# A change to a kernel

A Trainium2 kernel in Tile. Each change is traced through the code before it is run; then its result is given, and at the end why.

## The inputs

From the reference program:

~~~python
D_MODEL = 1024
BATCH = 1
SEQ = 512
DEPTH = 1
DEC_BATCH = 8
DEC_SEQ = 8
PAST_LEN = 2048
PAGE_SIZE = 128
HEAD_DIM = 64
FOX_HEADS = 8
FOX_KV_HEADS = 2
FOX_REP = FOX_HEADS // FOX_KV_HEADS
NSA_HEADS = 8
NSA_GROUPS = 2
NSA_REP = NSA_HEADS // NSA_GROUPS
CMP_STRIDE = 16
CMP_BLOCK = 2 * CMP_STRIDE
CMP_HIDDEN = 2 * HEAD_DIM
SEL_BLOCK = 64
N_SELECT = 16
WINDOW = 512
Q_BLOCK = 128
D_FF = 4 * D_MODEL
RMS_EPS = 1e-6
FORCE_BONUS = 1.0e4
FOX_QW = FOX_HEADS * HEAD_DIM
FOX_KVW = FOX_KV_HEADS * HEAD_DIM
NSA_QW = NSA_HEADS * HEAD_DIM
NSA_KVW = NSA_GROUPS * HEAD_DIM
IN_SPLITS = (FOX_QW, FOX_KVW, FOX_KVW, FOX_HEADS, NSA_QW, 6 * NSA_KVW, 3 * NSA_HEADS, 2 * D_MODEL)
IN_COLS = sum(IN_SPLITS)
IN_OFFSETS = tuple(int(o) for o in np.cumsum(IN_SPLITS)[:-1])
kernel_name = 'fox_nsa_gated_hybrid_step'
~~~

The reference program's inputs, by name, type and shape:

~~~text
x_prompt: float32 [1, 512, 1024]
x_sample: float32 [8, 8, 1024]
cache_fox_kv: float32 [1, 160, 128, 2, 2, 64]
cache_fox_logf: float32 [1, 160, 128, 8]
cache_nsa_kv: float32 [1, 160, 128, 4, 2, 64]
state_win_kv: float32 [1, 8, 512, 2, 2, 64]
page_table: int32 [8, 16]
c_prompt: float32 [1, 1024]
c_sample: float32 [8, 1024]
norm1_g: float32 [1, 1024]
norm2_g: float32 [1, 1024]
w_ada: float32 [1, 1024, 6144]
b_ada: float32 [1, 6144]
w_in: float32 [1, 1024, 4128]
b_fox_f: float32 [1, 8]
fox_qn_g: float32 [1, 64]
fox_kn_g: float32 [1, 64]
nsa_qn_g: float32 [1, 64]
nsa_kn_cmp_g: float32 [1, 64]
nsa_kn_slc_g: float32 [1, 64]
nsa_kn_win_g: float32 [1, 64]
cmp_pos_k: float32 [1, 32, 64]
cmp_w1_k: float32 [1, 2048, 128]
cmp_w2_k: float32 [1, 128, 64]
cmp_pos_v: float32 [1, 32, 64]
cmp_w1_v: float32 [1, 2048, 128]
cmp_w2_v: float32 [1, 128, 64]
w_br_fox: float32 [1, 512, 1024]
w_br_nsa: float32 [1, 512, 1024]
w_out: float32 [1, 1024, 1024]
w_up: float32 [1, 1024, 4096]
w_down: float32 [1, 4096, 1024]
~~~

## The kernel

This version passes the check below. Parts that the changes do not touch are left out, as marked.

~~~python
from contextlib import ExitStack, nullcontext
import concourse.bass as bass
import concourse.tile as tile
from concourse import mybir
F32 = mybir.dt.float32
F32R = mybir.dt.float32r
BF16 = mybir.dt.bfloat16
I32 = mybir.dt.int32
AF = mybir.ActivationFunctionType
OP = mybir.AluOpType
AX = mybir.AxisListType
P = 128
D = 1024
NK = D // P
SEQ = 512
NB = 8
NS = 64
NT = SEQ + NS
HALF = NT // 2
TOK = 2080
# ... lines 21 to 27 left out
TILES = [(0, 128), (128, 128), (256, 128), (384, 128), (512, 64)]
def dram(ap, offset, pattern):
    return bass.AP(tensor=ap.tensor, offset=ap.offset + offset, ap=pattern)
def three(a, b):
    return ((a[0], b[0]), (a[1], b[0]), (a[0], b[1]))
class Step:
# ... lines 34 to 39 stand in the diff
        self.keep = self.pool("keep", self.top)
        self.ps = self.top.enter_context(tc.tile_pool(name="ps", bufs=1, space=bass.MemoryType.PSUM))
        self.small = self.pool("small", self.top, bufs=2)
    def pool(self, name, ctx, bufs=1, **kw):
        return ctx.enter_context(self.tc.tile_pool(name=name, bufs=bufs, reuse_waits="tile", **kw))
    def bank(self, tag, bufs, name):
        return self.ps.tile([P, 512], F32, tag=tag, bufs=bufs, name=name)
    def trb(self, name):
        return self.bank("tr", 2, name)
    def mmb(self, name):
        return self.bank("mm", 4, name)
# ... lines 51 to 60 stand in the diff
        if op1 is None:
            self.nc.vector.tensor_scalar(out, a, s1, s2, op0=op0, **kw)
        else:
            self.nc.vector.tensor_scalar(out, a, s1, s2, op0=op0, op1=op1, **kw)
    def stt(self, out, a, s, b, op0, op1):
        self.nc.vector.scalar_tensor_tensor(out, a, s, b, op0=op0, op1=op1)
    def act(self, out, in_, f=AF.Copy, **kw):
        self.nc.scalar.activation(out, in_, f, **kw)
    def cp(self, out, in_):
        self.nc.vector.tensor_copy(out, in_)
# ... lines 71 to 76 left out
    def iota(self, out, pattern, base=0, mult=0):
        self.nc.gpsimd.iota(out, pattern=pattern, base=base, channel_multiplier=mult,
                            allow_small_or_imprecise_dtypes=True)
    def split(self, h, l, x, eng=None):
        self.act(h, x)
        (eng or self.nc.vector).tensor_tensor(l, x, h.bitcast(F32), op=OP.subtract)
# ... lines 83 to 98 left out
    def gather(self, out, rows, idx):
        self.nc.gpsimd.indirect_dma_start(out=out, out_offset=None, in_=rows,
                                          in_offset=bass.IndirectOffsetOnAxis(ap=idx, axis=0))
    def by_page(self, b, pieces):
        nc = self.nc
        for p in range(16):
            with self.tc.issue_after(self.paged[-16]) if len(self.paged) >= 16 else nullcontext():
                n = nc.sync.value_load(self.ptp[0:1, 16 * b + p:16 * b + p + 1], min_val=0, max_val=NPHYS - 1)
                page = self.I["cache_nsa_kv"][0, bass.ds(n, 1)].rearrange("o (q c) e g d -> (o q) c (e g d)", q=8)
                for t, cs, es in pieces:
                    ins = nc.sync.dma_start(t[8 * p:8 * p + 8], page[:, cs, es])
                self.paged.append(ins.ins)
    def stream(self, pool, src, shape, tag, uid, raws=2, bufs=2, parts=2):
        nc = self.nc
        wh = pool.tile(shape, F32R, tag=tag + "h", bufs=bufs, name=f"{tag}h{uid}")
        wl = pool.tile(shape, F32R, tag=tag + "l", bufs=bufs, name=f"{tag}l{uid}")
        n = shape[1] // parts
        for i in range(parts):
            s = slice(n * i, n * i + n)
            raw = pool.tile([P, n] + shape[2:], F32, tag=tag + "r", bufs=raws, name=f"{tag}r{uid}_{i}")
            for sl, a in src(s):
                nc.sync.dma_start(raw[sl], a)
            self.split(wh[:, s], wl[:, s], raw)
        return wh, wl
    @staticmethod
# ... lines 124 to 182 stand in the diff
        field("p31", [(OP.bitwise_and, 31)])
        field("g_row", [(OP.bitwise_and, 63), (OP.arith_shift_right, 5)])
        h_row = field("h_row", [(OP.bitwise_and, 63), (OP.arith_shift_right, 3)])
        sl = c("slope_i", [P, 1], I32)
# ... lines 187 to 219 stand in the diff
        nc.scalar.dma_start(c("bfox", [P, 8]), dram(I["b_fox_f"], 0, [[0, P], [1, 8]]))
# ... lines 221 to 229 stand in the diff
        nc.vector.memset(self.cT, 0.0)
        bc = self.trb("bc")
        for k in range(NK):
            self.tr(bc[:, 16 * k:16 * k + 9], c9t[:, P * k:P * k + P])
        self.ts(self.cT[:, :, 0:9], bc[:, 0:128].rearrange("p (k r) -> p k r", r=16)[:, :, 0:9], 0.5, None, OP.mult)
    def ada_load(self, ch, w):
        self.nc.sync.dma_start(w, self.I["w_ada"][0, :, 256 * ch:256 * ch + 256].rearrange("(k p) e -> p k e", p=P))
    def ada(self, ch, w, part, s):
        nc, cT, modT = self.nc, self.cT, self.modT
        pb = self.mmb(f"ada{ch}")
        for k in range(NK):
            j = k % 4
            self.mm(pb[32 * j:32 * j + 32, 0:256], cT[:, k, :], w[:, k, :], k < 4, k >= 4)
        self.copy(part, pb[:, 0:256])
        tb = self.trb(f"adat{ch}")
        for j in range(2):
            self.tr(tb[:, P * j:P * j + P], part[:, P * j:P * j + P])
# ... lines 247 to 257 stand in the diff
            e = ch % 2
            w = a[:, 2048 * e:2048 * e + 2048].rearrange("p (k c) -> p k c", k=NK)
            self.ada_load(ch, w)
# ... lines 261 to 297 stand in the diff
                for i in range(4):
# ... lines 299 to 305 stand in the diff
            self.tr(tb[:, P * kv:P * kv + P], part[:, P * kv:P * kv + P])
        self.nc.vector.tensor_reduce(self.cmpb, tb[:, 0:256].rearrange("p (k i r) -> p k r i", k=2, i=4)[:, :, 0, :],
                                     axis=AX.X, op=OP.add)
    def silu2(self, pool, hb, W, bias, tag, uid):
        xb = pool.tile([P, W], F32, tag=tag + "x", name=f"{tag}x{uid}")
        self.act(xb, hb, AF.Identity, bias=bias)
        th = pool.tile([P, W], F32, tag=tag + "t", bufs=2, name=f"{tag}t{uid}")
        self.act(th, xb, AF.Tanh, scale=0.5)
        self.stt(th, th, 1.0, xb, OP.add, OP.mult)
        return th
    def rms_cols(self, pool, ob, n, G, tag, uid):
        ov = ob[:n, 0:64 * G].rearrange("p (g d) -> p g d", d=64)
        sq = pool.tile([P, G, 64], F32, tag=tag + "q", name=f"{tag}q{uid}")
        self.act(sq[:n], ov, AF.Square)
        ss = self.small.tile([P, G], F32, tag=tag + "s", name=f"{tag}s{uid}")
        self.nc.vector.tensor_reduce(ss[:n], sq[:n], axis=AX.X, op=OP.add)
        rs = self.small.tile([P, G], F32, tag=tag + "r", name=f"{tag}r{uid}")
        self.rsqrt(rs[:n], ss[:n], 1.0 / 64)
# ... lines 324 to 386 stand in the diff
            cur, nxt = sc[i % 2], sc[(i + 1) % 2]
            self.tt(fl(nxt, 0, 16 - sh), fl(cur, 0, 16 - sh), fl(cur, sh, 16), OP.add)
            self.cp(fl(nxt, 16 - sh, 16), fl(cur, 16 - sh, 16))
        cur = sc[0]
        tot = pa.tile([P, NB, 8], F32, name="tot")
        self.cp(tot, cur[:, :, 0, :])
        xb = self.mmb("xsuf")
        self.mm(xb[:, 0:64], triS, tot.rearrange("p b h -> p (b h)"), True, True)
# ... lines 395 to 404 stand in the diff
        for h in range(2):
            tb = self.trb(f"nt{n}_{i}{h}")
# ... lines 407 to 419 stand in the diff
            self.tt(s, s, coef[:, k, 1:9, None].to_broadcast([P, NB, 8]), OP.mult)
            self.tt(s, s, shift[:, k, 1:9, None].to_broadcast([P, NB, 8]), OP.add)
    def split_rows(self, hf, hH, hL):
        for k in range(NK):
            self.split(hH[:, k], hL[:, k], hf[:, k])
    def split_pack(self, h2, x, eng=None):
        self.act(h2[:, 0:NT], x)
        for o, n, i in ((NT + NS, SEQ, 0), (NT, NS, SEQ)):
            (eng or self.nc.vector).tensor_tensor(h2[:, o:o + n], x[:, i:i + n], h2[:, i:i + n].bitcast(F32),
                                                  op=OP.subtract)
# ... lines 430 to 432 left out
    def rows_mm(self, pb, i, n, terms, c0=0):
        if i < 4:
            h, l = slice(P * i, P * i + P), slice(NT + NS + P * i, NT + NS + P * i + P)
            todo = [(a[:, s], w) for a, (wh, wl) in terms for s, w in ((h, wh), (l, wh), (h, wl))]
        else:
            todo = [(a[:, SEQ:SEQ + P], w) for a, ws in terms for w in ws]
        for c, (a, w) in enumerate(todo):
            self.mm(pb[:, 0:n], a, w, c == 0, c == len(todo) - 1)
    def zc(self, c0, n):
# ... lines 442 to 452 stand in the diff
                o = TOK + 2208 + 264 * (ci % 2)
                self.fold(self.zv(i, c0, n), pb[:, 0:n], self.r1[:NS, o:o + n])
    def head_norm(self, pz, uid, c0, nh, gain=None):
        nc = self.nc
        ss = self.small.tile([P, 5, nh], F32, tag=f"hss{nh}", name=f"hss{uid}")
        rs = self.small.tile([P, 5, nh], F32, tag=f"hrs{nh}", name=f"hrs{uid}")
        nc.vector.memset(ss[64:128, 4, :], 1.0)
        for i, (t0, m) in enumerate(TILES):
            if pz is None:
                sq = self.r1[:, TOK + 1056 + 512 * (i % 2):TOK + 1056 + 512 * (i % 2) + 64 * nh].rearrange(
                    "p (h d) -> p h d", d=64)
            else:
                sq = pz.tile([P, nh, 64], F32, tag="zsq", bufs=2, name=f"zsq{uid}{i}")
# ... lines 466 to 492 left out
        lf = lf3.rearrange("p i h -> p (i h)")
# ... lines 494 to 510 left out
    def sample_q(self, bd, c0, gi):
        self.nc.vector.memset(bd, 0.0)
        tb = self.trb(f"sq{gi}")
        for p in range(4):
            self.tr(tb[:, NS * p:NS * p + NS], self.zS[:, c0 + P * p:c0 + P * p + P])
        for g in range(2):
            for r in range(4):
                e, q = r % 2, 2 * g + r // 2
                self.act(bd[64 * g:64 * g + 64, :, g, r, :],
                         tb[64 * e:64 * e + 64, NS * q:NS * q + NS].rearrange("p (b t) -> p b t", t=8),
                         scale=self.gcol[64 * e:64 * e + 64, gi:gi + 1])
    def sample_kv(self):
        tb = self.trb("skn")
# ... lines 524 to 533 left out
        for kv in range(2):
# ... lines 535 to 544 left out
    def cmp_prompt_b(self, pk, pc):
        hb = self.mmb("phid")
        for jj in range(4):
            ws = []
            for n_ in "kv":
                w1 = pk.tile([P, 4, P], F32, tag="w1", bufs=4, name=f"pw1{n_}{jj}")
                self.nc.sync.dma_start(w1, self.I[f"cmp_w1_{n_}"][0, 512 * jj:512 * jj + 512].rearrange(
                    "(j p) h -> p j h", p=P))
                ws.append(w1)
            for i in range(4):
                n = 4 * jj + i
                for kv in range(2):
                    self.mm(hb[64 * kv:64 * kv + 64, 0:P], self.pxT[kv][:, n % 8, n // 8:n // 8 + 64], ws[kv][:, i, :],
                            n == 0, n == 15)
        self.phs = self.r1[:, TOK + 2080:TOK + 2208]
        self.copy(self.phs, hb[:, 0:P])
# ... lines 561 to 573 stand in the diff
    def cmp_prompt_e(self, pc):
        tb = self.trb("pkct")
        self.tr(tb[:, 0:32], self.pkn[:32].rearrange("p g d -> p (g d)"))
        kt = pc.tile([P, 32], F32, name="pkt")
        self.act(kt, tb[:, 0:32], scale=self.gcol[:, 2:3])
        for g in range(2):
            lo = slice(64 * g, 64 * g + 64)
            hi = slice(64 - 64 * g, 128 - 64 * g)
# ... lines 582 to 590 left out
    def prompt_attention(self, pk, pn, pp):
# ... lines 592 to 594 left out
        self.iota(cpos, [[16, 32]], base=31)
# ... lines 596 to 607 left out
        for br, r in [(br, r) for r in range(4) for br in ("slc", "win")] + [("fox", r) for r in range(4)]:
# ... lines 609 to 623 left out
            E = [None, None]
# ... lines 625 to 638 left out
                self.oT = self.keep.tile([P, 8, NT], F32, tag="r1", bufs=1, name="oT")
# ... lines 640 to 654 left out
    def kstack(self, pp, br, c0, tag="kst"):
        tb = self.trb(f"kt{br}")
# ... lines 657 to 670 left out
    def qstack(self, pp, which, c0, gi, rp, early=False):
# ... lines 672 to 697 left out
    def scores(self, pp, br, r, g, q, kst, row):
# ... lines 699 to 701 left out
        E = pp.tile([P, 1280], F32, tag="S", bufs=4, name=f"S{u}")
# ... lines 703 to 726 left out
        for ks in ((0,), (1,), (2, 3)):
# ... lines 728 to 746 left out
        ob = self.ob
# ... lines 748 to 780 left out
        tb = self.trb(f"ct{r}")
# ... lines 782 to 800 left out
        self.iota(cpos, [[16, 127]], base=31 - 2048)
        rc = s1.tile([P, 127], F32, name="rc")
        self.ts(rc, cpos, slope, None, OP.mult)
        pb = self.mmb("csc")
# ... lines 805 to 808 left out
        pc = s1.tile([P, 4, P], F32, name="pc")
# ... lines 810 to 819 left out
        tb = self.trb("cpt")
# ... lines 821 to 831 left out
        pb = self.mmb("imp")
# ... lines 833 to 864 left out
        pb = self.mmb("selx")
# ... lines 866 to 875 left out
        pb = self.mmb("gts")
# ... lines 877 to 888 left out
        pb = self.mmb("cumn")
# ... lines 890 to 892 left out
        tb = self.trb("ncnt")
# ... lines 894 to 939 left out
        self.iota(ramp, [[4, 4], [1, 4], [16, P]], base=-2048)
# ... lines 941 to 959 left out
        for hf in range(2):
# ... lines 961 to 972 left out
        nc, small = self.nc, self.small
# ... lines 974 to 1015 left out
        tb = self.trb(f"wk{b}")
# ... lines 1017 to 1020 left out
        pb = self.mmb(f"sn{b}")
# ... lines 1022 to 1027 left out
        pb = self.mmb(f"sw{b}")
# ... lines 1029 to 1053 left out
        ob = self.so
# ... lines 1055 to 1066 left out
        tb = self.trb(f"spw{b}")
# ... lines 1068 to 1087 left out
        nc, I = self.nc, self.I
# ... lines 1089 to 1131 left out
        for hf in range(2):
# ... lines 1133 to 1142 left out
        nc, I = self.nc, self.I
# ... lines 1144 to 1160 left out
    def mlp(self, pf, hH, hL, x2, acc):
        nc, I, O = self.nc, self.I, self.O
# ... lines 1163 to 1183 left out
        for blk in range(NBLK):
            us = up(blk)
            wd = []
            for q in range(2):
                v = I["w_down"][0, 512 * blk + 256 * q:512 * blk + 256 * q + 256, :].rearrange("(k p) c -> p k c", p=P)
                w = self.stream(pf, lambda s, v=v: [((slice(None),), v[:, s])], [P, 2, D], "wd", f"{blk}{q}",
                                raws=3, bufs=2)
                wd += [(w[0][:, k], w[1][:, k]) for k in range(2)]
            for i, (t0, m) in enumerate(TILES):
                for hf in range(2):
                    cs = slice(512 * hf, 512 * hf + 512)
# ... lines 1195 to 1209 left out
    def run(self):
        nc, I, O, keep = self.nc, self.I, self.O, self.keep
        self.modT = keep.tile([P, 48, 9], F32, name="modT")
        self.gate = keep.tile([P, 5, 24], F32, name="gate")
        self.logf = keep.tile([P, 5, 8], F32, name="logf")
        octx = ExitStack()
        op = self.pool("op", octx)
        self.kcT = op.tile([P, NB, P], F32, name="kcT")
        self.vc = op.tile([P, NB, P], F32, name="vc")
        self.Dt = op.tile([P, NB, 16, 8], F32, name="Dt")
        self.bdF = op.tile([P, NB, 2, 4, 8], F32, name="bdF")
        self.bdN = op.tile([P, NB, 2, 4, 8], F32, name="bdN")
        self.knT = op.tile([P, 3, NS], F32, name="knT")
# ... lines 1223 to 1265 stand in the diff
        self.r1 = keep.tile([P, 5 * D], F32, tag="r1", bufs=1, name="r1w")
        self.zS = self.r1[:NS, 0:TOK]
# ... lines 1268 to 1280 stand in the diff
            self.ada_later()
            self.cmp_prompt_a(pk, pc)
            self.project(pw, 2, 1816, 264, h2)
            self.ada_later()
            self.head_norm(None, "sk", C_SK, 2, 1)
            self.cmp_prompt_b(pk, pc)
            self.project(pw, 3, 512, 264, h2)
# ... lines 1288 to 1307 left out
            self.kslc = self.kstack(pk, "slc", C_SK, "w1")
            self.qnsa = self.qstack(pk, "nsa", C_NQ, 1, 0, early=True)
            self.project(pw, 7, 256, 256, h2)
            self.ada_later()
        with ExitStack() as c:
            pn = self.pool("pn", c)
            pp = self.pp = self.pool("pp", c)
            self.prompt_attention(pk, pn, pp)
        kctx.close()
# ... lines 1317 to 1323 stand in the diff
                self.sample_prepare(sq, s1)
            sp = self.pool("sp", c)
            self.sample_attention(sp)
        octx.close()
        mctx = ExitStack()
        pm = self.pool("pm", mctx)
        mix2 = pm.tile([P, NK, 2 * NT], F32R, name="mix2")
        with ExitStack() as c:
            pq = self.pool("pq", c)
            hH = pq.tile([P, NK, NT], F32R, name="hH2")
# ... lines 1334 to 1336 left out
        x2 = keep.tile([P, 5, D], F32, tag="r1", bufs=1, name="x2")
        hf = keep.tile([P, NK, NT], F32, tag="r2", bufs=1, name="hf2")
# ... lines 1339 to 1352 left out
    def x_rows(self, i):
        t0, m = TILES[i]
        return self.I["x_prompt"][0, t0:t0 + m] if i < 4 else self.I["x_sample"].rearrange("b t d -> (b t) d")
# ... lines 1356 to 1369 left out
def kernel(**inputs):
# ... lines 1371 to 1374 left out
    arrays, I, O = {}, {}, {}
    for name in INS:
        a = np.ascontiguousarray(inputs[name])
        arrays[f"in_{name}"] = a
        I[name] = nc.dram_tensor(f"in_{name}", a.shape, mybir.dt.from_np(a.dtype), kind="ExternalInput").ap()
    for name, shape in OUTS:
        O[name] = nc.dram_tensor(f"out_{name}", shape, F32, kind="ExternalOutput").ap()
# ... lines 1382 to 1385 left out
~~~

## The check

Each version is built for the chip and then run in the instruction-level simulator with its race detector on. The run must end, and the outputs must be finite and agree with the reference within bounds. A version can fail by a data race, a semaphore race, a deadlock, NaN or inf, wrong values, a read of memory that it has not written, or a refusal by the build. The simulator fills memory that was never written with NaN and refuses most reads of bytes that still belong to an earlier tile. Tile gives a tile its slot at its first write; tiles of one tag take their slots in the order in which the code first writes them, while other ready work may be reordered; a deadlock over slots is found when the kernel is built.

## Change 1, to the kernel above

~~~diff
--- before.py
+++ after.py
@@ -34,6 +34,7 @@
     def __init__(self, tc, I, O):
         self.tc, self.nc, self.I, self.O = tc, tc.nc, I, O
         self.turn = 0
+        self.chain = None
         self.paged = []
         self.top = ExitStack()
         self.const = self.pool("const", self.top)
@@ -51,10 +52,16 @@
     def accb(self, name):
         return self.bank("acc", 2, name)
     def mm(self, out, a, b, start, stop):
-        self.nc.tensor.matmul(out, a, b, start=start, stop=stop, skip_group_check=True)
+        self.link(self.nc.tensor.matmul(out, a, b, start=start, stop=stop, skip_group_check=True))
     def tr(self, out, in_):
         n = in_.shape[0]
-        self.nc.tensor.transpose(out, in_, self.identF[:n, :n])
+        self.link(self.nc.tensor.transpose(out, in_, self.identF[:n, :n]))
+    def link(self, ins):
+        if self.chain:
+            self.tc.add_manual_dep(ins.ins, self.chain, mybir.DependencyInfo(
+                mybir.DependencyClass.NoSync, mybir.DependencyReason.DATA), reason="order")
+        if self.chain is not None:
+            self.chain = ins.ins.name
     def tt(self, out, a, b, op):
         self.nc.vector.tensor_tensor(out, a, b, op=op)
     def ts(self, out, a, s1, s2, op0, op1=None, **kw):
@@ -124,59 +131,74 @@
     def cols(w, c0, n):
         v = w[0, :, c0:c0 + n].rearrange("(k p) c -> p k c", p=P)
         return lambda s: [((slice(None),), v[:, s])]
-    def constants(self, pa, pd):
-        nc, I, const, small = self.nc, self.I, self.const, self.small
-        ts, cp = self.ts, self.cp
-        def c(name, shape, dt=F32):
-            t = const.tile(shape, dt, name=name)
-            setattr(self, name, t)
-            return t
-        pt = c("pt", [P, NB], I32)
-        ptr = pa.tile([16, NB], I32, name="ptr")
+    def const_tile(self, name, shape, dt=F32):
+        t = self.const.tile(shape, dt, name=name)
+        setattr(self, name, t)
+        return t
+    def field(self, name, ops):
+        t = self.const.tile([P, 1], I32, name=name + "_i")
+        src = self.pidx
+        for op, v in ops:
+            self.ts(t, src, v, None, op)
+            src = t
+        self.cp(self.const_tile(name, [P, 1]), src)
+        return t
+    def page_rows(self, pe):
+        nc, I, ts, cp, c = self.nc, self.I, self.ts, self.cp, self.const_tile
+        ptr = pe.tile([16, NB], I32, name="ptr")
         nc.sync.dma_start(ptr, dram(I["page_table"], 0, [[1, 16], [16, NB]]))
-        self.c9 = pd.tile([9, D], F32, tag="ro", bufs=4, name="c9")
-        nc.sync.dma_start(self.c9[0:1], I["c_prompt"])
-        nc.sync.dma_start(self.c9[1:9], I["c_sample"])
-        self.cmp_raw(pa)
         nc.sync.dma_start(c("ptp", [1, P], I32), I["page_table"].rearrange("b n -> (b n)")[None, :])
-        pidx = c("pidx", [P, 1], I32)
-        nc.gpsimd.iota(pidx, pattern=[[0, 1]], base=0, channel_multiplier=1)
-        pgi = pa.tile([16, P], I32, name="pgi")
+        pgi = pe.tile([16, P], I32, name="pgi")
         nc.gpsimd.iota(pgi, pattern=[[1, 16], [0, 8]], base=0, channel_multiplier=-1)
-        pgs = pa.tile([16, P], F32, name="pgs")
+        nc.gpsimd.iota(c("pidx", [P, 1], I32), pattern=[[0, 1]], base=0, channel_multiplier=1)
+        nc.gpsimd.iota(c("jp", [P, P], I32), pattern=[[1, P]], base=0, channel_multiplier=-1)
+        pgs = pe.tile([16, P], F32, name="pgs")
         ts(pgs, pgi, 0.0, None, OP.is_equal)
-        ptf = pa.tile([16, NB], F32, name="ptf")
+        self.field("t_row", [(OP.bitwise_and, 7)])
+        ptf = pe.tile([16, NB], F32, name="ptf")
         cp(ptf, ptr)
         b0 = self.trb("b0")
         self.mm(b0[:, 0:NB], pgs, ptf, True, True)
-        cp(pt, b0[:, 0:NB])
-        jp = c("jp", [P, P], I32)
-        nc.gpsimd.iota(jp, pattern=[[1, P]], base=0, channel_multiplier=-1)
-        def field(name, ops):
-            t = const.tile([P, 1], I32, name=name + "_i")
-            src = pidx
-            for op, v in ops:
-                ts(t, src, v, None, op)
-                src = t
-            f = c(name, [P, 1])
-            cp(f, src)
-            return t
-        field("t_row", [(OP.bitwise_and, 7)])
+        cp(c("pt", [P, NB], I32), b0[:, 0:NB])
         self.ck_idx = c("ck_idx", [P, NB], I32)
-        ts(self.ck_idx, pt, 8.0, self.t_row, OP.mult, OP.add)
+        ts(self.ck_idx, self.pt, 8.0, self.t_row, OP.mult, OP.add)
         self.tok_idx = c("tok_idx", [P, 2, 16, NB], I32)
-        for h in range(2):
-            for j in range(16):
-                ts(self.tok_idx[:, h, j, :], self.ck_idx, 32.0, float(2 * j + h), OP.mult, OP.add)
+        for j in range(16):
+            ts(self.tok_idx[:, 0, j, :], self.ck_idx, 32.0, float(2 * j), OP.mult, OP.add)
+        ts(c("identF", [P, P]), self.jp, 0.0, None, OP.is_equal)
+        self.nsa_rows = I["cache_nsa_kv"].rearrange("o n t (h e) g d -> (o n t h) (e g d)", h=2)
+        self.fox_rows = I["cache_fox_kv"].rearrange("o n (q t) e g d -> (o n q) (t e g d)", q=32)
+        self.lf_rows = I["cache_fox_logf"].rearrange("o n (q t) h -> (o n q) (t h)", q=8)
+    def constants(self):
+        nc, I, ts, cp, c = self.nc, self.I, self.ts, self.cp, self.const_tile
+        gains = c("gains", [8, P])
+        pos = c("pos", [32, P])
+        chan = c("chan", [64, P])
+        for i, n in enumerate("kv"):
+            nc.scalar.dma_start(pos[16 * i:16 * i + 16], I[f"cmp_pos_{n}"].rearrange("o (j c) d -> (o j) (c d)", c=2))
+        nc.scalar.dma_start(chan[0:48], I["b_ada"].rearrange("o (j p) -> (o j) p", p=P))
+        nc.scalar.dma_start(chan[48:56], I["norm1_g"].rearrange("o (j p) -> (o j) p", p=P))
+        nc.scalar.dma_start(chan[56:64], I["norm2_g"].rearrange("o (j p) -> (o j) p", p=P))
+        for i, n in enumerate(["fox_qn_g", "nsa_qn_g", "nsa_kn_cmp_g"]):
+            nc.scalar.dma_start(gains[i:i + 1].rearrange("o (a d) -> o a d", a=2),
+                                dram(I[n], 0, [[64, 1], [0, 2], [1, 64]]))
+        b1 = self.trb("b1")
+        self.tr(b1[:, 72:104], pos)
+        self.tr(b1[:, 8:72], chan)
+        self.tr(b1[:, 0:3], gains[0:3])
+        cp(c("posT", [P, 32]), b1[:, 72:104])
+        cp(c("chT", [P, 64]), b1[:, 8:72])
+        gcol = c("gcol", [P, 3])
+        ts(gcol[:, 0:2], b1[:, 0:2], 0.125, None, OP.mult)
+        cp(gcol[:, 2:3], b1[:, 2:3])
+    def late_constants(self):
+        nc, I, ts, c, jp, field = self.nc, self.I, self.ts, self.const_tile, self.jp, self.field
+        for j in range(16):
+            ts(self.tok_idx[:, 1, j, :], self.ck_idx, 32.0, float(2 * j + 1), OP.mult, OP.add)
         self.q_idx = c("q_idx", [P, 4, NB], I32)
         for h in range(4):
             ts(self.q_idx[:, h, :], self.ck_idx, 4.0, float(h), OP.mult, OP.add)
-        self.nsa_rows = I["cache_nsa_kv"].rearrange("o n t (h e) g d -> (o n t h) (e g d)", h=2)
-        self.fox_rows = I["cache_fox_kv"].rearrange("o n (q t) e g d -> (o n q) (t e g d)", q=32)
-        self.lf_rows = I["cache_fox_logf"].rearrange("o n (q t) h -> (o n q) (t h)", q=8)
-        ts(c("identF", [P, P]), jp, 0.0, None, OP.is_equal)
-        ones = c("ones", [P, P])
-        nc.vector.memset(ones, 1.0)
+        nc.vector.memset(c("ones", [P, P]), 1.0)
         field("prow", [])
         field("p_hi", [(OP.arith_shift_right, 3)])
         field("p63", [(OP.bitwise_and, 63)])
@@ -187,33 +209,6 @@
         ts(sl, h_row, -1.0, 126.0, OP.mult, OP.add)
         ts(sl, sl, 23, None, OP.logical_shift_left)
         self.slope = sl.bitcast(F32)
-        gains = c("gains", [8, P])
-        for i, n in enumerate(["fox_qn_g", "nsa_qn_g", "nsa_kn_cmp_g"]):
-            nc.scalar.dma_start(gains[i:i + 1].rearrange("o (a d) -> o a d", a=2),
-                              dram(I[n], 0, [[64, 1], [0, 2], [1, 64]]))
-        pos = c("pos", [32, P])
-        for i, n in enumerate("kv"):
-            nc.scalar.dma_start(pos[16 * i:16 * i + 16], I[f"cmp_pos_{n}"].rearrange("o (j c) d -> (o j) (c d)", c=2))
-        chan = c("chan", [64, P])
-        nc.scalar.dma_start(chan[0:48], I["b_ada"].rearrange("o (j p) -> (o j) p", p=P))
-        nc.scalar.dma_start(chan[48:56], I["norm1_g"].rearrange("o (j p) -> (o j) p", p=P))
-        nc.scalar.dma_start(chan[56:64], I["norm2_g"].rearrange("o (j p) -> (o j) p", p=P))
-        b1 = self.trb("b1")
-        self.tr(b1[:, 0:3], gains[0:3])
-        self.tr(b1[:, 8:72], chan)
-        self.tr(b1[:, 72:104], pos)
-        gcol = c("gcol", [P, 3])
-        ts(gcol[:, 0:2], b1[:, 0:2], 0.125, None, OP.mult)
-        cp(gcol[:, 2:3], b1[:, 2:3])
-        cp(c("chT", [P, 64]), b1[:, 8:72])
-        cp(c("posT", [P, 32]), b1[:, 72:104])
-    def late_constants(self):
-        nc, I, ts = self.nc, self.I, self.ts
-        const, jp = self.const, self.jp
-        def c(name, shape, dt=F32):
-            t = const.tile(shape, dt, name=name)
-            setattr(self, name, t)
-            return t
         kgain = c("kgain", [P, 3, 64])
         for i, n in enumerate(["fox_kn_g", "nsa_kn_slc_g", "nsa_kn_win_g"]):
             nc.scalar.dma_start(kgain[:, i, :], dram(I[n], 0, [[0, P], [1, 64]]))
@@ -221,9 +216,12 @@
         ts(c("identB", [P, P], BF16), jp, 0.0, None, OP.is_equal)
         ts(c("diagB", [P, P], BF16), jp, 0.0, NEG, OP.is_gt, OP.mult)
         ts(c("triU", [P, P]), jp, 0.0, None, OP.is_ge)
-    def ada_start(self, pa):
-        nc, c9 = self.nc, self.c9
-        c9t = pa.tile([9, D], F32, tag="ro", bufs=4, name="c9t")
+    def ada_start(self, pl):
+        nc = self.nc
+        c9 = pl.tile([9, D], F32, tag="ro", bufs=4, name="c9")
+        nc.sync.dma_start(c9[0:1], self.I["c_prompt"])
+        nc.sync.dma_start(c9[1:9], self.I["c_sample"])
+        c9t = pl.tile([9, D], F32, tag="ro", bufs=4, name="c9t")
         self.act(c9t, c9, AF.Tanh, scale=0.5)
         self.stt(c9t, c9t, 1.0, c9, OP.add, OP.mult)
         self.cT = self.adw[:, 4736:4992].rearrange("p (k r) -> p k r", k=NK)
@@ -247,11 +245,12 @@
         nc.vector.tensor_reduce(s, tb[:, 0:256].rearrange("p (j g r) -> p j r g", j=2, g=4)[:, :, 0:9, :],
                                 axis=AX.X, op=OP.add)
         self.tt(modT[:, 2 * ch:2 * ch + 2, :], s, self.chT[:, 2 * ch:2 * ch + 2, None].to_broadcast([P, 2, 9]), OP.add)
-    def ada_first(self, pa, ch):
-        w = pa.tile([P, NK, 256], F32, tag="wada", bufs=2, name=f"wada{ch}")
+    def ada_first_load(self, pe, ch):
+        w = self.adas[ch] = pe.tile([P, NK, 256], F32, tag="big", bufs=3, name=f"wada{ch}")
         self.ada_load(ch, w)
-        self.ada(ch, w, pa.tile([P, 256], F32, tag="adap", bufs=2, name=f"adap{ch}"),
-                 pa.tile([P, 2, 9], F32, tag="adas", bufs=2, name=f"adas{ch}"))
+    def ada_first(self, pe, ch):
+        self.ada(ch, self.adas[ch], pe.tile([P, 256], F32, tag="adap", bufs=2, name=f"adap{ch}"),
+                 pe.tile([P, 2, 9], F32, tag="adas", bufs=2, name=f"adas{ch}"))
     def ada_later(self, n=1):
         a = self.adw
         for ch in range(self.adn, min(self.adn + n, 24)):
@@ -261,37 +260,37 @@
             self.ada(ch, w, a[:, 4096 + 256 * e:4352 + 256 * e],
                      a[:, 4608 + 18 * e:4626 + 18 * e].rearrange("p (j r) -> p j r", j=2))
         self.adn = min(self.adn + n, 24)
-    def cmp_raw(self, pa):
-        self.w1raw = []
+    def cmp_raw(self, pe, kv):
+        n = "kv"[kv]
+        raw = pe.tile([P, 16, P], F32, tag="big", bufs=3, name=f"w1raw{n}")
+        self.nc.sync.dma_start(raw, self.I[f"cmp_w1_{n}"][0].rearrange("(j p) h -> p j h", p=P))
+        self.w1raw.append(raw)
+    def cmp_weights(self, pl):
+        r1 = self.keep.tile([P, 5 * D], F32R, tag="r1", bufs=1, name="w1hlk")
+        w1 = [r1[:, 0:4 * D].rearrange("p (e j h) -> p e j h", e=2, j=16),
+              pl.tile([P, 2, 16, P], F32R, name="w1hlv")]
+        self.cmpw = [(w[:, 0], w[:, 1]) for w in w1]
+        for i in (0, 2, 1, 3):
+            for kv in range(2):
+                s = slice(4 * i, 4 * i + 4)
+                self.split(w1[kv][:, 0, s], w1[kv][:, 1, s], self.w1raw[kv][:, s])
+        self.ring = []
+        for i in range(3):
+            xh = pl.tile([P, 514], F32R, name=f"xh{i}") if i else r1[:, 4 * D:4 * D + 514]
+            xl = pl.tile([P, 514], F32R, name=f"xl{i}")
+            self.nc.vector.memset(xh[:, 512:514].bitcast(F32), 0.0)
+            self.nc.vector.memset(xl[:, 512:514].bitcast(F32), 0.0)
+            self.ring.append((xh, xl))
+    def cmp_second(self):
+        self.w2 = []
         for n in "kv":
-            raw = pa.tile([P, 16, P], F32, tag="big", bufs=2, name=f"w1raw{n}")
-            self.nc.sync.dma_start(raw, self.I[f"cmp_w1_{n}"][0].rearrange("(j p) h -> p j h", p=P))
-            self.w1raw.append(raw)
-    def cmp_weights(self, pa, pb):
-        nc, I = self.nc, self.I
-        self.cmpw = []
-        self.cmpb = self.keep.tile([P, 2], F32, name="cmpb")
-        for kv, n in enumerate("kv"):
-            raw = self.w1raw[kv]
-            w1 = (self.keep.tile([P, 2, 16, P], F32R, tag="r1", bufs=1, name="w1hlk") if kv == 0
-                  else pa.tile([P, 2, 16, P], F32R, name="w1hlv"))
-            for i in range(4):
-                s = slice(4 * i, 4 * i + 4)
-                self.split(w1[:, 0, s], w1[:, 1, s], raw[:, s])
             w2 = self.keep.tile([P, 64], F32, name=f"w2{n}")
             w2r = self.keep.tile([P, 64], F32, name=f"w2raw{n}")
-            nc.scalar.dma_start(w2r, I[f"cmp_w2_{n}"][0])
+            self.nc.scalar.dma_start(w2r, self.I[f"cmp_w2_{n}"][0])
             self.ts(w2, w2r, 0.5, None, OP.mult)
-            self.cmpw.append((w1[:, 0], w1[:, 1], w2, self.cmpb[:, kv:kv + 1]))
-        self.ring = []
-        for i in range(4):
-            xh = pa.tile([P, 514], F32R, name=f"xh{i}")
-            xl = pa.tile([P, 514], F32R, name=f"xl{i}")
-            nc.vector.memset(xh[:, 512:514].bitcast(F32), 0.0)
-            nc.vector.memset(xl[:, 512:514].bitcast(F32), 0.0)
-            self.ring.append((xh, xl))
-        self.ringn = 0
-    def cmp_bias(self, pa):
+            self.w2.append(w2)
+    def cmp_bias(self, pe):
+        self.cmpb = self.keep.tile([P, 2], F32, name="cmpb")
         pb = self.mmb("posb")
         for kv in range(2):
             for j in range(4):
@@ -299,7 +298,7 @@
                     n = 16 * kv + 4 * j + i
                     self.mm(pb[32 * i:32 * i + 32, P * kv:P * kv + P], self.posT[:, n:n + 1].to_broadcast([P, 32]),
                             self.w1raw[kv][:, 4 * j + i, :], j == 0, j == 3)
-        part = pa.tile([P, 256], F32, tag="adap", bufs=2, name="posp")
+        part = pe.tile([P, 256], F32, tag="adap", bufs=2, name="posp")
         self.act(part, pb[:, 0:256])
         tb = self.trb("posbt")
         for kv in range(2):
@@ -324,63 +323,135 @@
         kn = pool.tile([P, G, 64], F32, tag=tag + "n", name=f"{tag}n{uid}")
         self.tt(kn[:n], ov, rs[:n, :, None].to_broadcast([n, G, 64]), OP.mult)
         return kn
-    def cmp_load(self, pa, b, q):
-        if b in (5, 7):
-            if q % 2 == 0:
-                self.pg = pa.tile([P, 8, 256], F32, tag="cpg", bufs=2, name=f"cpg{b}_{q}")
-                self.by_page(b, [(self.pg, slice(4 * q, 4 * q + 8), slice(0, 256))])
-            r = self.pg[:, 4 * (q % 2):4 * (q % 2) + 4]
-        else:
-            r = pa.tile([P, 4, 256], F32, tag="craw", bufs=6, name=f"craw{b}_{q}")
+    BY_PAGE = (2, 3, 6)
+    def cmp_pages(self, pe, b):
+        self.cpg[b] = pe.tile([P, 16, 256], F32, tag="cpg", bufs=2, name=f"cpg{b}")
+        self.by_page(b, [(self.cpg[b], slice(0, 16), slice(0, 256))])
+    def cmp_load(self, pe, n):
+        i, q = n // 4, n % 4
+        rs = []
+        for b in (2 * i, 2 * i + 1):
+            if b in self.BY_PAGE:
+                rs.append(self.cpg[b][:, 4 * q:4 * q + 4])
+                continue
+            r = pe.tile([P, 4, 256], F32, tag="craw", bufs=4, name=f"craw{b}_{q}")
             for c in range(4):
                 self.gather(r[:, c, :], self.nsa_rows, self.tok_idx[:, 0, 4 * q + c, b:b + 1])
-        o = pa.tile([P, 2, 2, 4, 64], F32, tag="ro", bufs=4, name=f"ro{b}_{q}")
-        self.cp(o.rearrange("p e g c d -> p c e g d"), r.rearrange("p c (e g d) -> p c e g d", e=2, g=2))
-        return o
-    def cmp_start(self, pa, i):
-        self.hid = [(self.mmb if i % 2 else self.accb)(f"hid{i}{kv}") for kv in range(2)]
-    def cmp_step(self, pa, i, j):
-        if j % 2 == 0:
-            self.ros = [self.cmp_load(pa, b, j // 2) for b in (2 * i, 2 * i + 1)]
+            rs.append(r)
+        self.raws[n] = rs
+    def cmp_order(self, pl, n):
+        self.ros[n] = []
+        for e, r in enumerate(self.raws.pop(n)):
+            o = pl.tile([P, 2, 2, 4, 64], F32, tag="ro", bufs=4, name=f"ro{n}_{e}")
+            self.cp(o.rearrange("p e g c d -> p c e g d"), r.rearrange("p c (e g d) -> p c e g d", e=2, g=2))
+            self.ros[n].append(o)
+    def rows_turn(self, u):
+        n, j, kv = u // 4, (u // 2) % 8, u % 2
+        xh, xl = self.ring[u % 3]
+        tb = self.trb(f"ct{u}")
+        for s in range(2):
+            for g in range(2):
+                self.tr(tb[:, P * (2 * s + g):P * (2 * s + g) + P],
+                        self.ros[n][s][:, kv, g, 2 * (j % 2):2 * (j % 2) + 2, :].rearrange("p c d -> p (c d)"))
+        self.split(xh[:, 0:512], xl[:, 0:512], tb)
+    def cmp_hidden(self, u):
+        i, j, kv = u // 16, (u // 2) % 8, u % 2
+        if u % 16 == 0:
+            self.hid[i] = [(self.accb if i % 2 else self.mmb)(f"hid{i}{e}") for e in range(2)]
+        wh, wl = self.cmpw[kv]
+        n = 6 * j
+        for w, x in three((wh, wl), self.ring[u % 3]):
+            for half in range(2):
+                self.mm(self.hid[i][kv], w[:, 8 * half + j, :], x[:, half:half + 512], n == 0, n == 47)
+                n += 1
+    def cmp_act(self, pl, i):
+        self.ths = [self.silu2(pl, self.hid[i][kv], 512, self.cmpb[:, kv:kv + 1], "cs", f"{i}{kv}") for kv in range(2)]
+    def cmp_out(self, pl, i, kv):
+        ob = self.mmb(f"co{i}{kv}")
+        for s in range(4):
+            self.mm(ob[:, 64 * s:64 * s + 64], self.ths[kv][:, P * s:P * s + P], self.w2[kv], True, True)
+        if kv == 0:
+            self.kn = self.rms_cols(pl, ob, P, 4, "kn", f"{i}")
+        else:
+            self.cp(self.vc[:, 2 * i:2 * i + 2, :], ob[:, 0:256].rearrange("p (b e) -> p b e", b=2))
+    def cmp_keys(self, i):
+        tb = self.trb(f"kct{i}")
+        for j in range(2):
+            self.tr(tb[:, P * j:P * j + P], self.kn[:, 2 * j:2 * j + 2, :].rearrange("p g d -> p (g d)"))
+        self.act(self.kcT[:, 2 * i:2 * i + 2, :], tb[:, 0:256].rearrange("p (b n) -> p b n", b=2),
+                 scale=self.gcol[:, 2:3])
+    def first_stage(self, pl, pe, hf):
+        nc = self.nc
+        self.chain = ""
+        self.w1raw, self.cpg, self.raws, self.ros, self.hid, self.adas = [], {}, {}, {}, {}, {}
+        xs = []
+        def load_x():
+            k = len(xs)
+            xs.append(pe.tile([P, D], F32, tag="x", bufs=2, name=f"x{k}"))
+            nc.sync.dma_start(xs[k][:TILES[k][1]], self.x_rows(k))
+        def norm(k):
+            self.norm_tile(xs[k], 0, k, xs[k], hf, junk=pl.tile([P, D], BF16, tag="csx", name=f"sq{k}"))
+        self.page_rows(pe)
+        self.cmp_load(pe, 0)
+        self.cmp_load(pe, 1)
+        self.cmp_raw(pe, 0)
+        load_x()
+        self.cmp_raw(pe, 1)
+        self.ada_start(pl)
+        self.constants()
+        self.cmp_weights(pl)
+        self.cmp_second()
+        load_x()
+        self.cmp_bias(pe)
+        norm(0)
+        self.cmp_pages(pe, 2)
+        ada = [4, 0, 5, 1, 6, 2, 7, 3]
+        todo = {u: [] for u in range(64)}
+        for k in range(4):
+            todo[1 + 4 * k] += [lambda k=k: norm(k + 1)]
+        for k in range(3):
+            todo[2 * k] += [load_x]
+        for k in range(8):
+            todo[4 * k] += [lambda k=k: self.ada_first_load(pe, ada[k])]
+            todo[7 + 4 * k] += [lambda k=k: self.ada_first(pe, ada[k])]
+        todo[1] += [lambda: self.cmp_pages(pe, 3)]
+        todo[8] += [self.late_constants]
+        todo[32] += [lambda: self.cmp_pages(pe, 6)]
+        todo[36] += [lambda: self.forget_load(pe)]
+        todo[50] += [lambda: self.forget_sums(pe)]
+        for k in range(4):
+            todo[40 + 3 * k] += [lambda k=k: self.modulate(0, hf, range(2 * k, 2 * k + 2))]
+        todo[52] += [lambda: nc.sync.dma_start(self.hfd, hf)]
+        for i in range(3):
+            todo[16 * i + 15] += [lambda i=i: self.cmp_act(pl, i)]
+            todo[16 * i + 18] += [lambda i=i: self.cmp_out(pl, i, 0)]
+            todo[16 * i + 19] += [lambda i=i: self.cmp_out(pl, i, 1)]
+            todo[16 * i + 22] += [lambda i=i: self.cmp_keys(i)]
+        self.cmp_order(pl, 0)
+        self.rows_turn(0)
+        for u in range(64):
+            n = u // 4
+            if u % 4 == 0 and n + 2 < 16:
+                self.cmp_load(pe, n + 2)
+            if u % 4 == 1 and n + 1 < 16:
+                self.cmp_order(pl, n + 1)
+            if u + 1 < 64:
+                self.rows_turn(u + 1)
+            self.cmp_hidden(u)
+            for f in todo[u]:
+                f()
+        self.chain = None
+        self.cmp_act(pl, 3)
         for kv in range(2):
-            wh, wl = self.cmpw[kv][0:2]
-            hb = self.hid[kv]
-            xh, xl = self.ring[self.ringn % len(self.ring)]
-            self.ringn += 1
-            tb = self.trb(f"ct{i}{kv}{j}")
-            for s in range(2):
-                for g in range(2):
-                    self.tr(tb[:, P * (2 * s + g):P * (2 * s + g) + P],
-                            self.ros[s][:, kv, g, 2 * (j % 2):2 * (j % 2) + 2, :].rearrange("p c d -> p (c d)"))
-            self.split(xh[:, 0:512], xl[:, 0:512], tb)
-            n = 6 * j
-            for w, x in three((wh, wl), (xh, xl)):
-                for half in range(2):
-                    self.mm(hb, w[:, 8 * half + j, :], x[:, half:half + 512], n == 0, n == 47)
-                    n += 1
-    def cmp_act(self, pa, i):
-        return [self.silu2(pa, self.hid[kv], 512, self.cmpw[kv][3], "cs", f"{i}{kv}") for kv in range(2)]
-    def cmp_end(self, pa, i, ths):
-        for kv in range(2):
-            w2, th = self.cmpw[kv][2], ths[kv]
-            ob = self.mmb(f"co{i}{kv}")
-            for s in range(4):
-                self.mm(ob[:, 64 * s:64 * s + 64], th[:, P * s:P * s + P], w2, True, True)
-            if kv == 0:
-                kn = self.rms_cols(pa, ob, P, 4, "kn", f"{i}")
-                tb = self.trb(f"kct{i}")
-                for j in range(2):
-                    self.tr(tb[:, P * j:P * j + P], kn[:, 2 * j:2 * j + 2, :].rearrange("p g d -> p (g d)"))
-                self.act(self.kcT[:, 2 * i:2 * i + 2, :], tb[:, 0:256].rearrange("p (b n) -> p b n", b=2),
-                         scale=self.gcol[:, 2:3])
-            else:
-                self.cp(self.vc[:, 2 * i:2 * i + 2, :], ob[:, 0:256].rearrange("p (b e) -> p b e", b=2))
+            self.cmp_out(pl, 3, kv)
+        self.cmp_keys(3)
+    def forget_load(self, pa):
+        self.lf = [pa.tile([P, NB, 16, 8], F32, tag="big", bufs=3, name=f"lf{i}") for i in range(2)]
+        for b in range(NB):
+            self.gather(self.lf[0][:, b].rearrange("p c h -> p (c h)"), self.lf_rows, self.ck_idx[:, b:b + 1])
     def forget_sums(self, pa):
-        nc = self.nc
-        sc = [pa.tile([P, NB, 16, 8], F32, tag="big", bufs=2, name=f"lf{i}") for i in range(2)]
-        for b in range(NB):
-            self.gather(sc[0][:, b].rearrange("p c h -> p (c h)"), self.lf_rows, self.ck_idx[:, b:b + 1])
-        triS = pa.tile([P, P], F32, name="triS")
+        nc, sc = self.nc, self.lf
+        triS = pa.tile([P, 256], F32, tag="adap", bufs=2, name="triS")[:, 0:P]
         self.ts(triS, self.jp, 0.0, None, OP.is_lt)
         fl = lambda t, a, e: t[:, :, a:e, :].rearrange("p b c h -> p b (c h)")
         for i, sh in enumerate((1, 2, 4, 8)):
@@ -395,10 +466,10 @@
         self.cp(tot, xb[:, 0:64].rearrange("p (b h) -> p b h", h=8))
         self.tt(self.Dt[:, :, 0:15, :], cur[:, :, 1:16, :], tot[:, :, None, :].to_broadcast([P, NB, 15, 8]), OP.add)
         self.cp(self.Dt[:, :, 15, :], tot)
-    def norm_tile(self, sq, n, i, x, hf):
+    def norm_tile(self, sq, n, i, x, hf, junk=None):
         t0, m = TILES[i]
         ss = self.small.tile([P, 1], F32, tag="nss", name=f"nss{n}_{i}")
-        self.act(sq[:m], x[:m], AF.Square, accum_out=ss[:m])
+        self.act((sq if junk is None else junk)[:m], x[:m], AF.Square, accum_out=ss[:m])
         rs = self.small.tile([P, 1], F32, tag="nrs", name=f"nrs{n}_{i}")
         self.rsqrt(rs[:m], ss[:m], 1.0 / D)
         self.ts(sq[:m], x[:m], rs[:m], None, OP.mult)
@@ -407,13 +478,16 @@
             for k in range(4):
                 self.tr(tb[:, P * k:P * k + m], sq[:m, 512 * h + P * k:512 * h + P * k + P])
             self.copy(hf[:, 4 * h:4 * h + 4, t0:t0 + m], tb.rearrange("p (k t) -> p k t", k=4)[:, :, 0:m])
-    def modulate(self, n, hf):
+    def modulate(self, n, hf, ks=range(NK)):
         mod = self.modT
-        coef = self.keep.tile([P, NK, 9], F32, tag="coef", bufs=1, name=f"coef{n}")
-        self.stt(coef, mod[:, 24 * n + 8:24 * n + 16, :], 1.0,
-                 self.chT[:, 48 + 8 * n:56 + 8 * n, None].to_broadcast([P, NK, 9]), OP.add, OP.mult)
+        if ks[0] == 0:
+            self.coef = self.keep.tile([P, NK, 9], F32, tag="coef", bufs=1, name=f"coef{n}")
+        coef = self.coef
+        a, e = ks[0], ks[-1] + 1
+        self.stt(coef[:, a:e], mod[:, 24 * n + 8 + a:24 * n + 8 + e, :], 1.0,
+                 self.chT[:, 48 + 8 * n + a:48 + 8 * n + e, None].to_broadcast([P, e - a, 9]), OP.add, OP.mult)
         shift = mod[:, 24 * n:24 * n + 8, :]
-        for k in range(NK):
+        for k in ks:
             v = hf[:, k, 0:SEQ]
             self.ts(v, v, coef[:, k, 0:1], shift[:, k, 0:1], OP.mult, OP.add)
             s = hf[:, k, SEQ:NT].rearrange("p (b t) -> p b t", t=8)
@@ -442,11 +516,13 @@
         return self.zF[:, :, c0:c0 + n] if c0 < C_NQ else self.zN[:, :, c0 - C_NQ:c0 - C_NQ + n]
     def zv(self, i, c0, n):
         return self.zc(c0, n)[:, i] if i < 4 else self.zS[:, c0:c0 + n]
-    def project(self, pw, ci, c0, n, h2):
+    def project(self, pw, ci, c0, n, h2, between=()):
         w = self.stream(pw, self.cols(self.I["w_in"], c0, n), [P, NK, n], "win", ci, raws=3)
         for i, (t0, m) in enumerate(TILES):
             pb = self.mmb(f"z{ci}_{i}")
-            self.rows_mm(pb, i, n, [(h2[:, k], (w[0][:, k, :], w[1][:, k, :])) for k in range(NK)])
+            self.rows_mm(pb, i, n, [(h2[k], (w[0][:, k, :], w[1][:, k, :])) for k in range(NK)])
+            if i < len(between):
+                between[i]()
             if i < 4:
                 self.copy(self.zv(i, c0, n), pb[:, 0:n])
             else:
@@ -561,13 +637,13 @@
     def cmp_prompt_c(self, pc):
         tb = self.trb("phT")
         self.tr(tb[:, 0:P], self.phs)
-        self.pth = [self.silu2(pc, tb[:, 64 * kv:64 * kv + 64], 64, self.cmpw[kv][3], "ps", str(kv)) for kv in range(2)]
+        self.pth = [self.silu2(pc, tb[:, 64 * kv:64 * kv + 64], 64, self.cmpb[:, kv:kv + 1], "ps", str(kv)) for kv in range(2)]
     def cmp_prompt_d(self, pc):
         ob = self.mmb("pco")
         for kv in range(2):
             for g in range(2):
                 self.mm(ob[:32, 128 * kv + 64 * g:128 * kv + 64 * g + 64], self.pth[kv][:, 32 * g:32 * g + 32],
-                        self.cmpw[kv][2], True, True)
+                        self.w2[kv], True, True)
         self.pvs = pc.tile([32, P], F32, name="pvs")
         self.cp(self.pvs, ob[:32, 128:256])
         self.pkn = self.rms_cols(pc, ob, 32, 2, "pn", "")
@@ -1223,43 +1299,11 @@
         self.vnew = op.tile([NS, 3, P], F32, name="vnew")
         self.adw = keep.tile([P, 5 * D], F32, tag="r2", bufs=1, name="adw")
         hf = self.adw[:, 0:NK * NT].rearrange("p (k t) -> p k t", k=NK)
-        with ExitStack() as c:
-            pa, pb, pd = [self.pool(n, c) for n in ("pa", "pb", "pd")]
-            self.constants(pb, pd)
-            xs = []
-            def load_x():
-                k = len(xs)
-                xs.append(pd.tile([P, 2, D], F32, tag="cpg", bufs=2, name=f"x{k}"))
-                nc.sync.dma_start(xs[k][:TILES[k][1], 0], self.x_rows(k))
-            load_x()
-            load_x()
-            self.ada_start(pd)
-            self.cmp_weights(pa, pb)
-            self.late_constants()
-            ths = None
-            ada = [4, 5, 6, 7, 0, 1, 2, 3]
-            for i in range(4):
-                self.cmp_start(pd, i)
-                for j in range(NK):
-                    self.cmp_step(pd, i, j)
-                    if j % 2 == 1 and ada:
-                        self.ada_first(pb, ada.pop(0))
-                    if (i, j) == (0, 4):
-                        self.cmp_bias(pb)
-                    if j == 1 and i:
-                        self.cmp_end(pd, i - 1, ths)
-                    if i == 0 and j < 5:
-                        self.norm_tile(xs[j][:, 1], 0, j, xs[j][:, 0], hf)
-                        if len(xs) < 5:
-                            load_x()
-                    if (i, j) == (2, 0):
-                        self.modulate(0, hf)
-                        hfd = self.tc.dram_tile([P, NK, NT], F32, name="hfd")
-                        nc.sync.dma_start(hfd, hf)
-                    if (i, j) == (2, 4):
-                        self.forget_sums(pb)
-                ths = self.cmp_act(pd, i)
-            self.cmp_end(pd, 3, ths)
+        self.hfd = self.tc.dram_tile([P, NK, NT], F32, name="hfd")
+        actx = ExitStack()
+        pl, pe = [self.pool(n, actx) for n in ("pl", "pe")]
+        self.first_stage(pl, pe, hf)
+        actx.close()
         zctx = ExitStack()
         self.zF = self.pool("zf", zctx, side="right").tile([P, 4, C_NQ], F32, name="zF")
         self.zN = self.pool("zn", zctx).tile([P, 4, TOK - C_NQ], F32, name="zN")
@@ -1268,13 +1312,12 @@
         kctx = ExitStack()
         pk = self.pool("pk", kctx)
         with ExitStack() as c:
-            ph = self.pool("ph", c)
-            h2 = ph.tile([P, NK, 2 * NT], F32R, name="h2")
+            pw, pc, ph = [self.pool(n, c, side="right") for n in ("pw", "pc", "ph")]
+            h2 = []
             for k in range(NK):
-                self.split_pack(h2[:, k], hf[:, k])
+                h2.append(ph.tile([P, 2 * NT], F32R, name=f"h2_{k}"))
+                self.split_pack(h2[k], hf[:, k])
             self.adn = 8
-            pc = self.pool("pc", c)
-            pw = self.pool("pw", c)
             self.project(pw, 0, 1288, 264, h2)
             self.ada_later()
             self.project(pw, 1, 1552, 264, h2)
@@ -1317,7 +1360,7 @@
         zctx.close()
         with ExitStack() as c:
             hf = keep.tile([P, NK, NT], F32, tag="r2", bufs=1, name="hf1b")
-            nc.sync.dma_start(hf, hfd)
+            nc.sync.dma_start(hf, self.hfd)
             sq = self.pool("sq", c)
             with ExitStack() as c1:
                 s1 = self.pool("s1", c1)
~~~

### Trace

**Step 1. The hunks in order.**
- `__init__`, `mm`, `tr`, `link`: every TensorE instruction may get a NoSync edge to the one before it.
- `const_tile`, `field`, `page_rows`, `constants`, `late_constants`: setup is split in three. `tok_idx[:, 1]`, `q_idx`, `ones` and most fields move later.
- `ada_start`, `ada_first_load`, `ada_first`: `c9` and `c9t` use `ro` in `pl`. `wada` uses `big`, bufs=3.
- `cmp_raw`, `cmp_weights`, `cmp_second`, `cmp_bias`: the k weights and `xh0` share `r1`. The ring drops to 3, and `self.w2` is new.
- `cmp_pages` through `first_stage`: a 64-turn pipeline. `craw` has 4, `cpg` 2 of 16 KiB, `x` 2.
- `forget_load`/`forget_sums`, `norm_tile(junk)`, `modulate(ks)`.
- `project(between)`, `h2` as a list, `cmpb`/`w2` users, pools `pw, pc, ph` on the right, `self.hfd`.

**Step 2. The chain.** `self.chain = ""` makes the first `link` add no edge but store a name. Later calls run `add_manual_dep(ins.ins, self.chain, ...)`, from the new instruction to the older name. This matches the direction of `issue_after`, whose edges run to the given instruction from the later ones. `self.chain = None` ends it. TensorE therefore runs in code order, and a deadlock can come from a TensorE instruction that waits, directly or through its data, on a slot released only by a later one. The following steps look for that.

**Step 3. Tag `big`, 3 slots.** First writes: w1rawk, w1rawv, wada4 (u=0), wada0 (u=4), wada5 (u=8), wada1 (u=12), and so on to u=28. The raws are last read by the splits and `cmp_bias`, before the loop. wada4 is read at u=7, before u=12. Load k at 4k needs load k-3, used at 4k-5. `lf0` at 36 and `lf1`, written at 50, find all wada uses finished by 35.

**Step 4. Tags `craw`, `cpg`, `ro`.** Loads 0 and 1 fill four `craw` slots. Load 2 at u=0 follows `cmp_order(pl, 0)`. Load 3 at u=4 follows order 1 at u=1. Load 4 (u=8) takes batches 2 and 3 from pages issued before the loop and at u=1. Load 12 at u=40 needs `cpg[6]`, issued at u=32. That tile reuses cpg2, last read by order 7 at u=25.
`ro`: c9, c9t, order 0, then order 1 on the c9 slots. Order 2 at u=5 needs `ros[0]`, last read by `rows_turn(3)` at u=2. Final order 15 comes at u=57, `rows_turn(60)` at u=59. The counts agree.

**Step 5. Tag `x`, 2 slots.** x0 and x1 load first, and norm(0) precedes the loop. x2 loads at u=0, x3 at u=2 (after norm(1) at u=1). x4 loads at u=4, yet its slot is x2's, released by norm(2) at u=5. Is this a cycle? The x4 DMA simply cannot be placed until norm(2) is. norm(2) needs x2, `csx`, `small` and `tr` banks, none from x4, and TensorE turns 4 and 5 need no data from x4. The DMAs behind it in code, such as wada0 (used at u=11), are other ready work. The first user of x4 is norm(4) at u=13. No cycle closes.

**Step 6. PSUM.** `tr` 2, `mm` 4, `acc` 2 make eight banks. hid0 holds two `mm` banks for u=0..15. ada4 and ada0 use the rest. If slots rotated strictly, ada5 at u=15 could want hid00, whose reader `cmp_act(0)` is appended after `ada_first` in `todo[15]`. That reader is ScalarE work that depends on nothing later in the chain than `cmp_hidden` up to 15, so it can run. Each hid bank has one group, with start only at `n == 0` and stop at 47, so no other `first_mm` clears its bits, the hazard the Trainium skill's PSUM page describes.

**Step 7. Ring and data indices.** At u=0 `rows_turn(1)` writes ring 1 while `cmp_hidden(0)` reads ring 0. At u=30, rows 31 writes ring 1 and hidden 30 reads ring 0. At u=63 no rows turn follows. For `x[:, half:half + 512]` with half=1 the last column is 512, which the memsets of `512:514` wrote. `r1[:, 4*D:4*D+514]` lies past the 4096 weight columns and inside 5120. `j=(u//2)%8` and `n%4 = j//2` agree with `ros[n]`. The page view puts token `16*q+c` in partition `8p+q`, the same as gather row `ck*32+2j`.

**Step 8. Definitions before use.** `identF` is written in `page_rows`, before the transposes of `ada_start`. `posT` and `chT` come in `constants`, before `cmp_bias` and `ada`. `cmpb` is written in `cmp_bias`, before `cmp_act(0)`. `self.w2` precedes u=18. `jp` is in `page_rows`. `tok_idx[:, 0]` alone is read before u=8. `gcol` precedes `cmp_keys`. The body of `rsqrt` is left out, so whether it needs a late constant is not visible.

**Step 9. Norm and modulation.** The scale of `sq=xs[k]` is in place on the same elements. Junk is BF16 on ScalarE with `accum_out` an F32 `ss`; the Trainium skill has that accumulator add fp32 results, so the sum is not kept in BF16. `csx` has one slot: the junks end at u=13 and `xb` starts at 15. Channels 0..7 are complete at u=35. `modulate` at 40, 43, 46, 49 covers k=0..7, `coef` is allocated at `ks[0] == 0`, and `hfd` is stored at 52. `hf` spans 4608 columns, below `cT` at 4736.

**Step 10. Silu and key tiles.** `cst` with 2 slots: written at 15, read at 18 and 19, written again at 31. `kn` is written at 18, read at 22, next written at 34. `triS` in `adap` follows all ada parts.

**Step 11. Space.** New `pl`: ro 16384, w1hlv 16384, xh 4112, xl 6168, csx 2048, cst 4096, kn 2048, total 51240. New `pe`: big 24576, cpg 32768, craw 16384, x 8192, adap 2048, adas 144, small setup 1088, tot 256, total 85456. Together 136696. The old three pools: 16384+16448+16384+16384+2048+144+512+1088+16384+24576+16384+2048+4096+2048+256 = 135184. Growth is 1512 bytes. `op` is 18688, printed `keep` about 44650 and `const` about 7000, which puts the whole above 207000 before `small`, of about 212,800. Left-out `keep` and `small` tiles prevent a final total; this remains open.

**Step 12. Projection.** `h2[k]` is a [P, 1152] tile, and `a[:, s]` works on it. The right-side pools open above `zf` and close before it, in reverse order. `between=()` adds no calls.

**Step 13. Weighing.** No fault was followed to an end. The riskiest access is x4's load into x2's slot, closed because norm(2) depends on nothing from x4. The tight SBUF total is the main remaining danger, then the unseen `rsqrt`. The forecast is a pass.

Verdict before the run: it passes the check (chance of passing: 80 in 100).

### Result

The version passed the check.

## Why change 1 passed

A near version deadlocked:

~~~text
DeadlockException: Deadlock detected!
Tile hssfk_3535 (needed by I-3537, InstMemset from kernel.py::535) is waiting for a slot of tag 'hss2' of pool 'small' (bufs=2); all of that tag's slots are held by hsssk_3089, hsswk_3325.
Tile r1w_2574 (needed by I-2925, InstMemset from kernel.py::615) is waiting for a slot of tag 'r1' of pool 'keep' (bufs=1); all of that tag's slots are held by w1hlk_230.
Tile sq1_577 (needed by I-579, InstActivation from kernel.py::75) is waiting for a slot of tag 'ro' of pool 'pl' (bufs=4); all of that tag's slots are held by ro0_0_504, ro0_1_506, ro1_0_560, ro1_1_562.
[cut]
~~~

From that version to this one:

~~~diff
--- before.py
+++ after.py
@@ -391,5 +391,5 @@
             nc.sync.dma_start(xs[k][:TILES[k][1]], self.x_rows(k))
         def norm(k):
-            self.norm_tile(xs[k], 0, k, xs[k], hf, junk=pl.tile([P, D], F32, tag="ro", bufs=4, name=f"sq{k}"))
+            self.norm_tile(xs[k], 0, k, xs[k], hf, junk=pl.tile([P, D], BF16, tag="csx", name=f"sq{k}"))
         self.page_rows(pe)
         self.cmp_load(pe, 0)
~~~

The easiest place to break was the junk output of `norm(1)`. At u=1 `cmp_order(pl, 1)` has filled the fourth `ro` slot, then `norm(1)` runs. `ros[0]` is last read by `rows_turn(3)`, at u=2.

In the near version the junk took tag `ro`. The message shows `sq1_577` waiting while the slots are held by `ro0_0_504, ro0_1_506, ro1_0_560, ro1_1_562`. Freeing the first pair needs the transposes of `rows_turn(3)`. `link` puts those behind the transposes of `norm(1)`, which need `sq[:m]` scaled by `rs`, hence the `ss` of the same Square that wants the slot. The cycle follows from the code; the message names only the slot waits. The `r1w` and `hssfk` waits are likely downstream.

Here `junk=pl.tile([P, D], BF16, tag="csx", ...)` uses a slot that no chained transpose has to free. Nothing reads the junk, each is done with its own Square, and the five norms end at u=13, before `cmp_act` first writes `xb` at u=15. At 1024 × 2 bytes it fits the 2048 bytes of `xb`.

The deciding rule comes from the slot rule stated under "The check" and the code's chain: a tile first written before a chained TensorE instruction that needs it must not wait for a slot freed only by a later chained one.

On a chip. No chip run of this version is shown, and a pass in the simulator leaves that open.

The trace in hindsight. The forecast was right. Step 9 decided it: "`csx` has one slot: the junks end at u=13 and `xb` starts at 15." Step 2 stated the danger correctly and step 4 placed the last read of `ros[0]` at u=2, but the trace never joined these to the junk tile and named x4's load as riskiest, so the key risk was closed without being singled out. The byte sums 51240, 85456, 136696 and 135184 recount correctly. The pass settles the open SBUF total of step 11, and in the simulator the left-out `rsqrt` body of step 8.

To carry over. When a change forces TensorE into code order, check for each new tile that feeds it, scratch outputs included, that the last reader of the slot it reuses does not stand later in that chain.
